# A change to a kernel

A Trainium2 kernel in Tile for eight cores. Each change is traced through the code before it is run; then its result is given, and at the end why.

## The inputs

From the reference program:

~~~python
D_MODEL = 1024
BATCH = 1
SEQ = 512
DEPTH = 1
ATT_GROUPS = ((128, 1), (512, 4), (2048, 16))
N_ATT_GROUPS = 3
ATT_HEADS_PER_GROUP = 4
ATT_HEAD_DIM = 128
N_ATT_HEADS = N_ATT_GROUPS * ATT_HEADS_PER_GROUP
ATT_GROUP_WIDTH = ATT_HEADS_PER_GROUP * ATT_HEAD_DIM
ATT_BLOCK = 128
ML_HEADS = 8
ML_QK_DIM = 64
ML_V_DIM = 128
ML_QK_WIDTH = ML_HEADS * ML_QK_DIM
ML_V_WIDTH = ML_HEADS * ML_V_DIM
ML_CHUNK = 64
CONV_WIDTH = 4
D_FF = 4 * D_MODEL
N_BUCKETS = 32
MAX_DISTANCE = 2048
N_BRANCHES = 2
EPS = 1e-6
IN_SPLITS = (
    N_ATT_GROUPS * ATT_GROUP_WIDTH,
    N_ATT_GROUPS * ATT_GROUP_WIDTH,
    N_ATT_GROUPS * ATT_GROUP_WIDTH,
    ML_QK_WIDTH,
    ML_QK_WIDTH,
    ML_V_WIDTH,
    ML_V_WIDTH,
    ML_HEADS,
    ML_HEADS,
    N_BRANCHES * D_MODEL,
)
D_IN = sum(IN_SPLITS)
kernel_name = 'hybrid_dilated_attn_mlstm_block'
_drawn_inputs = setup_float32
def setup_float32(seed: int = 0) -> dict:
    key = jax.random.key(0)
    ks = jax.random.split(key, 20)
    f32 = jnp.float32
    def w(k, shape, fan_in, gain=1.0):
        return jax.random.normal(k, shape, f32) * (gain * fan_in ** -0.5)
    def gain_vec(k, shape):
        return 1.0 + 0.02 * jax.random.normal(k, shape, f32)
    gate_bias_offset = jnp.stack([jnp.zeros((ML_HEADS,), f32),
                                  jnp.linspace(3.0, 6.0, ML_HEADS, dtype=f32)])
    return {
        'x': jax.random.normal(ks[0], (BATCH, SEQ, D_MODEL), f32),
        'c': jax.random.normal(ks[1], (BATCH, D_MODEL), f32),
        'w_ada': w(ks[2], (DEPTH, D_MODEL, 6 * D_MODEL), D_MODEL, 0.5),
        'b_ada': 0.02 * jax.random.normal(ks[3], (DEPTH, 6 * D_MODEL), f32),
        'norm1_g': gain_vec(ks[4], (DEPTH, D_MODEL)),
        'norm2_g': gain_vec(ks[5], (DEPTH, D_MODEL)),
        'w_in': w(ks[6], (DEPTH, D_MODEL, D_IN), D_MODEL),
        'b_if': gate_bias_offset + 0.1 * jax.random.normal(ks[7], (DEPTH, 2, ML_HEADS), f32),
        'conv_w': w(ks[8], (DEPTH, CONV_WIDTH, 2 * ML_QK_WIDTH), CONV_WIDTH),
        'conv_b': 0.02 * jax.random.normal(ks[9], (DEPTH, 2 * ML_QK_WIDTH), f32),
        'q_norm_g': gain_vec(ks[10], (DEPTH, ATT_HEAD_DIM)),
        'k_norm_g': gain_vec(ks[11], (DEPTH, ATT_HEAD_DIM)),
        'rel_bias': 0.5 * jax.random.normal(ks[12], (N_BUCKETS, N_ATT_HEADS), f32),
        'mlstm_norm_g': gain_vec(ks[13], (DEPTH, ML_V_WIDTH)),
        'w_att_out': w(ks[14], (DEPTH, ATT_GROUP_WIDTH, D_MODEL), ATT_GROUP_WIDTH),
        'w_ml_out': w(ks[15], (DEPTH, ML_V_WIDTH, D_MODEL), ML_V_WIDTH),
        'w_out': w(ks[16], (DEPTH, D_MODEL, D_MODEL), D_MODEL),
        'w_ff1': w(ks[17], (DEPTH, D_MODEL, D_FF), D_MODEL),
        'w_ff2': w(ks[18], (DEPTH, D_FF, D_MODEL), D_FF),
    }
def setup_float32(seed=0):
    import zlib
    import numpy as np
    out = dict(_drawn_inputs(seed))
    spreads = {}
    factors = {'norm1_g': 8.0,
     'norm2_g': 6.129,
     'conv_b': 64.0,
     'q_norm_g': 8.0,
     'k_norm_g': 8.0,
     'rel_bias': 4.803,
     'mlstm_norm_g': 38.786}
    for name, (base, spread) in spreads.items():
        noise = np.random.default_rng([zlib.crc32(name.encode()), seed]).standard_normal(out[name].shape)
        drawn = base * np.exp(spread * noise) if base else spread * noise
        out[name] = __import__('jax').numpy.asarray(drawn.astype(out[name].dtype))
    for name, factor in factors.items():
        out[name] = (out[name] * factor).astype(out[name].dtype)
    return out
def setup_inputs():
    return {k: jnp.asarray(v).astype(jnp.bfloat16) for k, v in setup_float32(0).items()}
~~~

## The kernel

This version passes the check below.

~~~python
import math
import numpy as np
import ml_dtypes
from concourse import mybir
import concourse.bass as bass
BF = mybir.dt.bfloat16
F32 = mybir.dt.float32
AF = mybir.ActivationFunctionType
OP = mybir.AluOpType
AX = mybir.AxisListType
GROUPS = [list(range(8))]
ALL = ("core_a", "core_b", "hbm")
NEG = -1.0e30
EPS = 1e-6
LAG = 4
O_AQ, O_AK, O_AV, O_MQ, O_MK, O_MV, O_MO, O_MI, O_G = 0, 1536, 3072, 4608, 5120, 5632, 6656, 7680, 7696
def input_shard_spec():
    return {
        "x": (None, ALL, None),
        "c": (None, ALL),
        "w_ada": (None, ALL, None),
        "w_att_out": (None, None, ALL),
        "w_ml_out": (None, None, ALL),
        "w_out": (None, None, ALL),
        "w_ff1": (None, None, ALL),
        "w_ff2": (None, ALL, None),
    }
def _bucket(dist):
    d = np.maximum(dist, 16).astype(np.float32)
    large = 16 + (np.log(d / np.float32(16)) / np.float32(math.log(2048 / 16)) * np.float32(16)).astype(np.int32)
    large = np.minimum(large, 31)
    return np.where(dist < 16, dist, large)
def _onehot():
    oh = np.zeros((33, 1536), np.float32)
    def put(f, delta, dil, ok):
        if ok:
            oh[int(_bucket(np.array(delta * dil))), f] = 1.0
        else:
            oh[32, f] = NEG
    for f in range(1024):
        d = 512 - f
        put(f, d, 1, 0 <= d <= 128)
    for f in range(256):
        d = 128 - f
        put(1024 + f, d, 4, 0 <= d <= 127)
        put(1280 + f, d // 4, 16, 0 <= d <= 127 and d % 4 == 0)
    return oh.astype(ml_dtypes.bfloat16)
def kernel(tc, ins, outs):
    nc = tc.nc
    out = outs[0]
    V, A, P, T, SP = nc.vector, nc.scalar, nc.gpsimd, nc.tensor, nc.sync
    pid = nc.partition_id()
    hh = pid // 2
    pp = pid % 2
    oh_d = nc.inline_tensor(_onehot(), name="oh_const")
    wrow_d = nc.dram_tensor("wrow_scratch", [1536], BF)
    w_in = ins["w_in"][0].rearrange("(k p) c -> p k c", p=128)
    with tc.sbuf_pool(name="dst", bufs=1) as db, \
            tc.sbuf_pool(name="sb", bufs=1) as sb, \
            tc.psum_pool(name="ps", bufs=7) as pp_ps, \
            tc.sbuf_pool(name="rot", bufs=2) as rot:
        def ps(shape, dt=F32, name="ps"):
            return pp_ps.tile(shape, dt, name=name, tag="ps")
        def ps1(shape, name):
            return pp_ps.tile(shape, F32, name=name, tag="px", bufs=1)
        def f32t(name):
            return rot.tile([128, 512], F32, name=name, tag="f32t", bufs=8)
        g1 = db.tile([128, 8, 16], F32, name="g1")
        ug = [db.tile([128, 4, 8, 64], BF, name=f"ug{i}") for i in range(2)]
        xT = db.tile([128, 8, 64], BF, name="xT")
        g2 = db.tile([128, 8, 32], F32, name="g2")
        h_all = [db.tile([128, 8, 256], BF, name=f"h_all{i}") for i in range(2)]
        att_all = [db.tile([128, 8, 128], BF, name=f"att_all{i}") for i in range(2)]
        ym_all = [db.tile([128, 8, 128], BF, name=f"ym_all{i}") for i in range(4)]
        xs_all = [db.tile([128, 8, 128], BF, name=f"xs_all{i}") for i in range(4)]
        ss_all = [db.tile([128, 512], BF, name=f"ss_all{i}") for i in range(2)]
        fr = [db.tile([128, 8, 128], BF, name=f"fr{j}") for j in range(3)]
        og = [db.tile([128, 8, 128], BF, name=f"og{j}") for j in range(3)]
        PIECES = ((0, 64), (64, 96), (96, 128))
        fl = [db.tile([128, 8, hi - lo], BF, name=f"fl{h}") for h, (lo, hi) in enumerate(PIECES)]
        ol = db.tile([128, 8, 128], BF, name="ol")
        dsts = [g1] + ug + [xT, g2] + h_all + att_all + ym_all + xs_all + ss_all + fr + og + fl + [ol]
        cc_cm = tc.collective(replica_groups=GROUPS, shared_outs=[d[:] for d in dsts], sems=len(dsts) + 1)
        cc = cc_cm.__enter__()
        sem_of = {id(d): cc.sems[i] for i, d in enumerate(dsts)}
        def gather(dst, src, pat="R p f -> S p R f"):
            cc.remote_dma_broadcast_einops(dst[:], src, remote_sem=sem_of[id(dst)], repeat=pat, sizes={"b": 8} if pat == SPREAD else None)
            cc.wait_inc(sem_of[id(dst)], 16, acquire=[dst[:]])
        def gather_cols(dst, src, sem, lo, hi):
            cc.remote_dma_broadcast_einops(dst[:, :, lo:hi], src, remote_sem=sem, repeat="R p f -> S p R f")
            cc.wait_inc(sem, 16, acquire=[dst[:, :, lo:hi]])
        SPREAD = "R (q b) f -> S (R q) b f"
        def alltoall(dst, src):
            cc.remote_dma_broadcast_einops(dst[:], src, remote_sem=sem_of[id(dst)], rearrange="R p S f -> S p R f")
            cc.wait_inc(sem_of[id(dst)], 16, acquire=[dst[:]])
        def sigmoid(dst, src):
            V.tensor_scalar(dst, src, -40.0, None, OP.max)
            A.activation(dst, dst, AF.Exp, scale=-1.0)
            A.activation(dst, dst, AF.Ln, bias=1.0)
            A.activation(dst, dst, AF.Exp, scale=-1.0)
        def warm(n):
            pwm = ps1([128, 512], "pwm")
            for _ in range(n):
                T.matmul(pwm[:], lhsT=ones_b[:, 0:128], rhs=ones_b[:], start=True, stop=True)
        ET = mybir.EngineType
        front = tc.manual_schedule(engines={ET.PE, ET.DVE, ET.Activation, ET.Pool, ET.SP})
        front.__enter__()
        ccol = sb.tile([128, 1], BF, name="ccol")
        A.dma_start(out=ccol[:], in_=ins["c"].rearrange("a p -> p a"))
        A.preload_act_table_set("natural_log_exp_and_others")
        xsh = sb.tile([64, 1024], BF, name="xsh")
        SP.dma_start(out=xsh[:], in_=ins["x"][0])
        wada1 = sb.tile([128, 2048], BF, name="wada1", tag="W4")
        wd = SP.dma_start(out=wada1[:], in_=ins["w_ada"][0, :, 0:2048])
        rows = sb.tile([64, 128], BF, name="rows")
        A.dma_start(out=rows[0:8, :], in_=ins["norm1_g"][0].rearrange("(k p) -> k p", p=128))
        A.dma_start(out=rows[16:64, :], in_=ins["b_ada"][0].rearrange("(k p) -> k p", p=128))
        A.dma_start(out=rows[8:16, :], in_=ins["norm2_g"][0].rearrange("(k p) -> k p", p=128))
        chain = [wd]
        def wload(dst, src, after=None):
            i = SP.dma_start(out=dst, in_=src)
            d = after if after is not None else (chain[-LAG] if len(chain) >= LAG else None)
            if d is not None:
                tc.add_manual_dep(i.ins, d.ins.name, mybir.DependencyInfo(mybir.DependencyClass.Sync, mybir.DependencyReason.DATA), reason="pace")
            chain.append(i)
            return i
        wqk = sb.tile([128, 8, 128], BF, name="wqk")
        wload(wqk[:, :, 0:64], w_in[:, :, bass.ds(pid * 64 + O_MQ, 64)])
        wload(wqk[:, :, 64:128], w_in[:, :, bass.ds(pid * 64 + O_MK, 64)])
        relt = sb.tile([32, 12], BF, name="relt")
        SP.dma_start(out=relt[:], in_=ins["rel_bias"][:, :])
        oh = sb.tile([33, 1536], BF, name="oh", tag="O3")
        SP.dma_start(out=oh[:], in_=oh_d[:, :])
        wmm = sb.tile([128, 8, 144], BF, name="wmm")
        SP.dma_start(out=wmm[:, 0:4, 0:128], in_=w_in[:, 0:4, bass.ds(pid * 128 + O_MV, 128)])
        rowb = sb.tile([128, 128], BF, name="rowb")
        V.memset(rowb[:], 0.0)
        bown = sb.tile([128, 2], BF, name="bown")
        V.memset(bown[:], 0.0)
        bif = sb.tile([1, 16], BF, name="bif")
        SP.dma_start(out=rowb[0:1, :], in_=ins["q_norm_g"][:, :])
        SP.dma_start(out=rowb[1:2, :], in_=ins["k_norm_g"][:, :])
        SP.dma_start(out=rowb[2:3, :], in_=ins["mlstm_norm_g"][:, bass.ds(pid * 128, 128)])
        SP.dma_start(out=rowb[3:7, :].rearrange("r (h c) -> r h c", h=2),
                    in_=ins["conv_w"][0].rearrange("r (h c) -> r h c", h=2)[:, :, bass.ds(pid * 64, 64)])
        SP.dma_start(out=rowb[7:8, :].rearrange("r (h c) -> r h c", h=2),
                    in_=ins["conv_b"].rearrange("r (h c) -> r h c", h=2)[:, :, bass.ds(pid * 64, 64)])
        SP.dma_start(out=bif[:], in_=ins["b_if"].rearrange("a b c -> a (b c)"))
        zer = sb.tile([128, 4], F32, name="zer")
        V.memset(zer[:], 0.0)
        ones_b = sb.tile([128, 512], BF, name="ones_b")
        V.memset(ones_b[:], 1.0)
        eps = sb.tile([128, 1], F32, name="eps")
        V.memset(eps[:], EPS)
        ones_f = sb.tile([128, 128], F32, name="ones_f")
        V.memset(ones_f[:], 1.0)
        own1 = sb.tile([128, 1], F32, name="own1")
        V.tensor_copy(own1[:], ones_f[:, bass.ds(pid, 1)])
        tri = sb.tile([128, 128], BF, name="tri")
        V.memset(tri[:], 0.0)
        idb = sb.tile([128, 128], BF, name="idb")
        P.affine_select(idb[:], ones_b[:, 0:128], pattern=[[1, 128]], compare_op=OP.is_equal, fill=0.0, base=0, channel_multiplier=-1)
        idr = sb.tile([128, 128], BF, name="idr")
        P.affine_select(idr[:], ones_b[:, 0:128], pattern=[[1, 128]], compare_op=OP.is_equal, fill=0.0, base=-127, channel_multiplier=1)
        idf = sb.tile([128, 128], F32, name="idf")
        P.affine_select(idf[:], ones_f[:], pattern=[[1, 128]], compare_op=OP.is_equal, fill=0.0, base=0, channel_multiplier=-1)
        warm(6)
        ss = sb.tile([64, 2], F32, name="ss")
        sq = sb.tile([64, 1024], BF, name="sq")
        A.activation(sq[:, 0:512], xsh[:, 0:512], AF.Square, accum_out=ss[:, 0:1])
        V.tensor_tensor_reduce(sq[:, 512:1024], xsh[:, 512:1024], xsh[:, 512:1024], 1.0, 0.0, OP.mult, OP.add, ss[:, 1:2])
        cf = sb.tile([128, 2], F32, name="cf")
        P.tensor_copy(cf[:, 0:1], ccol[:])
        P.tensor_scalar(cf[:, 1:2], cf[:, 0:1], -40.0, None, OP.max)
        P.affine_select(tri[:], tri[:], pattern=[[1, 128]], compare_op=OP.is_ge, fill=-1.0, base=0, channel_multiplier=-1)
        zrow = sb.tile([1, 512], F32, name="zrow")
        P.memset(zrow[:], 0.0)
        cFp = sb.tile([128, 4, 33], F32, name="cFp")
        P.memset(cFp[:], 0.0)
        sel = sb.tile([97, 128], BF, name="sel")
        P.memset(sel[:], 0.0)
        for q in range(4):
            P.memset(sel[32 * q:32 * q + 1, :], 1.0)
        selM = sb.tile([97, 128], BF, name="selM")
        P.memset(selM[:], 0.0)
        for q in range(2):
            P.memset(selM[32 * q:32 * q + 1, :], 1.0)
        relx = sb.tile([33, 3, 1], BF, name="relx")
        P.memset(relx[32:33, :, :], 1.0)
        rs1 = sb.tile([64, 1], F32, name="rs1")
        V.tensor_tensor(rs1[:], ss[:, 0:1], ss[:, 1:2], OP.add)
        A.activation(cf[:, 1:2], cf[:, 1:2], AF.Exp, scale=-1.0)
        A.activation(rs1[:], rs1[:], AF.Ln, scale=1.0 / 1024, bias=eps[0:64, :])
        A.activation(cf[:, 1:2], cf[:, 1:2], AF.Ln, bias=1.0)
        A.activation(rs1[:], rs1[:], AF.Exp, scale=-0.5)
        A.activation(cf[:, 1:2], cf[:, 1:2], AF.Exp, scale=-1.0)
        xn = sb.tile([64, 1024], BF, name="xn")
        V.tensor_scalar(xn[:, 0:512], xsh[:, 0:512], rs1[:], None, OP.mult)
        sc = sb.tile([128, 1], BF, name="sc")
        V.tensor_tensor(sc[:], cf[:, 0:1], cf[:, 1:2], OP.mult)
        V.tensor_scalar(xn[:, 512:1024], xsh[:, 512:1024], rs1[:], None, OP.mult)
        warm(2)
        us = sb.tile([128, 8, 64], BF, name="us")
        pts = []
        def own_tr(h):
            pt = ps([128, 4, 64], BF, "pt")
            for k in range(4):
                T.transpose(pt[:, k, :], xn[:, 512 * h + 128 * k:512 * h + 128 * k + 128], idb[0:64, 0:64])
            pts.append(pt)
        pa = ps([128, 16], F32, "pa")
        for b in range(16):
            T.matmul(pa[:, b:b + 1], lhsT=wada1[:, 128 * b:128 * b + 128], rhs=sc[:], start=True, stop=True)
        own_tr(0)
        own_tr(1)
        a1l = sb.tile([128, 16], F32, name="a1l")
        a1i = V.tensor_copy(a1l[:], pa[:])
        V.tensor_copy(us[:, 0:4, :], pts[0][:])
        gather(g1, a1l[:])
        gather(ug[0], us[:, 0:4, :], "R p k f -> S p k R f")
        ui = A.activation(us[:, 4:8, :], pts[1][:], AF.Copy)
        gather(ug[1], us[:, 4:8, :], "R p k f -> S p k R f")
        lneps = sb.tile([128, 1], F32, name="lneps")
        V.memset(lneps[:], math.log(EPS))
        tiny = sb.tile([128, 1], F32, name="tiny")
        V.memset(tiny[:], 1e-18)
        mean_b = sb.tile([128, 128], BF, name="mean_b")
        V.memset(mean_b[:], 1.0 / 128)
        MF = sb.tile([97, 512], BF, name="MF")
        P.memset(MF[:], 0.0)
        bigm = sb.tile([128, 4, 128], BF, name="bigm")
        P.memset(bigm[:], -NEG)
        P.affine_select(bigm[:], bigm[:], pattern=[[0, 4], [-1, 128]], compare_op=OP.is_gt, fill=0.0, base=0, channel_multiplier=1)
        mqT = sb.tile([128, 512], BF, name="mqT")
        mkT = sb.tile([128, 512], BF, name="mkT")
        P.memset(mqT[64:128, :], 0.0)
        P.memset(mkT[64:128, :], 0.0)
        for t in ss_all:
            P.memset(t[:], 0.0)
        pv = ps([128, 64], BF, "pv")
        T.transpose(pv[:], rows[:], idb[0:64, 0:64])
        vec = sb.tile([128, 64], F32, name="vec")
        V.tensor_copy(vec[:], pv[:])
        pxT = ps([128, 8, 64], BF, "pxT")
        for k in range(8):
            T.transpose(pxT[:, k, :], xsh[:, 128 * k:128 * k + 128], idb[0:64, 0:64])
        warm(8)
        xr = sb.tile([128, 8, 64], BF, name="xr")
        A.activation(xr[:], pxT[:], AF.Copy)
        ada = sb.tile([128, 6, 8], F32, name="ada")
        def ada_finish(lo, hi, src):
            v = ada[:, lo:hi, :].rearrange("p v k -> p (v k)")
            V.tensor_reduce(v, src[:].rearrange("p r f -> p f r"), AX.X, OP.add)
            V.tensor_tensor(v, v, vec[:, 16 + 8 * lo:16 + 8 * hi], OP.add)
        ada_finish(0, 2, g1)
        a1 = sb.tile([128, 8], F32, name="a1")
        V.scalar_tensor_tensor(a1[:], ada[:, 1, :], 1.0, vec[:, 0:8], OP.add, OP.mult)
        for g in range(3):
            V.tensor_copy(relx[0:32, g, :], relt[:, bass.ds(hh + 4 * g, 1)])
        wrow = sb.tile([1, 1536], BF, name="wrow", tag="R3")
        pws = []
        for n, (g, lo, hi) in enumerate(((0, 0, 512), (0, 512, 1024), (1, 1024, 1280), (2, 1280, 1536))):
            pw = ps([1, 512], F32, "pw")
            T.matmul(pw[:, 0:hi - lo], lhsT=relx[:, g, :], rhs=oh[:, lo:hi], start=True, stop=True)
            pws.append((pw, lo, hi))
        for k in range(8):
            v = ug[k // 4][:, k % 4, :, :]
            if k not in (1, 7):
                V.tensor_scalar(v, v, a1[:, k:k + 1], ada[:, 0, k:k + 1], OP.mult, OP.add)
            else:
                A.activation(v, v, AF.Identity, scale=a1[:, k:k + 1], bias=ada[:, 0, k:k + 1])
        wload(wmm[:, :, 128:144], w_in[:, :, O_MI:O_MI + 16], ui)
        wload(wmm[:, 4:8, 0:128], w_in[:, 4:8, bass.ds(pid * 128 + O_MV, 128)], ui)
        wak = [sb.tile([128, 8, 128], BF, name=f"wak{g}") for g in range(3)]
        waq = [sb.tile([128, 8, 128], BF, name=f"waq{g}") for g in range(3)]
        wv0 = sb.tile([128, 8, 128], BF, name="wv0")
        def wk_load(g, after=None):
            wload(wak[g][:], w_in[:, :, bass.ds(hh * 128 + O_AK + 512 * g, 128)], after)
        def wq_load(g, after=None):
            wload(waq[g][:], w_in[:, :, bass.ds(hh * 128 + O_AQ + 512 * g, 128)], after)
        wk_load(0)
        wq_load(0)
        def ut(k, lo=0, hi=8):
            return ug[k // 4][:, k % 4, lo:hi, :].rearrange("p r f -> p (r f)")
        uo = sb.tile([128, 8, 2, 128], BF, name="uo")
        for k in range(8):
            P.tensor_copy(uo[:, k, :, :], ut(k).rearrange("p (i r) -> p r i", r=4)[:, bass.ds(pp * 2, 2), :])
        for n in (1, 2, 3):
            pw, lo, hi = pws[n]
            last_a = A.activation(wrow[:, lo:hi], pw[:, 0:hi - lo], AF.Copy)
        for i in range(2):
            V.tensor_copy(bown[0:1, i:i + 1], bif[:, bass.ds(pid + 8 * i, 1)])
        last_v = V.tensor_copy(wrow[:, 0:512], pws[0][0][:])
        SP.dma_start(out=wrow_d.ap().rearrange("(p f) -> p f", p=1), in_=wrow[:])
        wload(wv0[:], w_in[:, :, bass.ds(hh * 128 + O_AV, 128)])
        alltoall(xT, xr[:])
        warm(1)
        front.__exit__(None, None, None)
        behind = [tc.issue_after(last_v.ins), tc.issue_after(last_a.ins)]
        for b in behind:
            b.__enter__()
        ms = tc.manual_schedule(engines={ET.PE, ET.SP, ET.DVE, ET.Activation})
        ms.__enter__()
        wk_load(1)
        wq_load(1)
        wk_load(2)
        wq_load(2)
        Tb = sb.tile([128, 513], BF, name="Tb")
        SP.dma_start(out=Tb[:], in_=bass.AP(tensor=wrow_d, offset=3 - pp * 2, ap=[[4, 128], [1, 513]]))
        Tb1 = sb.tile([128, 256], BF, name="Tb1")
        for g in (1, 2):
            src = bass.AP(tensor=wrow_d, offset=1024 + 256 * (g - 1) + 1, ap=[[1, 128], [1, 128]])
            SP.dma_start(out=Tb1[:, 128 * (g - 1):128 * g], in_=src)
        wmo = sb.tile([128, 8, 128], BF, name="wmo")
        wload(wmo[:], w_in[:, :, bass.ds(pid * 128 + O_MO, 128)])
        wav = sb.tile([128, 8, 256], BF, name="wav")
        for g in range(2):
            wload(wav[:, :, 128 * g:128 * g + 128], w_in[:, :, bass.ds(hh * 128 + O_AV + 512 * (g + 1), 128)])
        wg = [sb.tile([128, 8, 128], BF, name=f"wg{i}") for i in range(2)]
        for i in range(2):
            wload(wg[i][:], w_in[:, :, bass.ds(pid * 128 + O_G + 1024 * i, 128)])
        wada2 = sb.tile([128, 4096], BF, name="wada2", tag="C8")
        wload(wada2[:], ins["w_ada"][0, :, 2048:6144])
        wmlo = sb.tile([128, 8, 128], BF, name="wmlo")
        wload(wmlo[:], ins["w_ml_out"][0].rearrange("(p k) c -> p k c", p=128))
        wao = sb.tile([128, 4, 128], BF, name="wao")
        wload(wao[:], ins["w_att_out"][0].rearrange("(k p) c -> p k c", p=128))
        wo = sb.tile([128, 8, 128], BF, name="wo")
        wload(wo[:], ins["w_out"][0].rearrange("(p k) c -> p k c", p=128))
        wf1 = sb.tile([128, 8, 512], BF, name="wf1")
        wf2 = sb.tile([128, 4, 1024], BF, name="wf2")
        def wf1_load(lo, hi, after=None):
            wload(wf1[:, lo:hi, :], ins["w_ff1"][0].rearrange("(k p) c -> p k c", p=128)[:, lo:hi, :], after)
        wf1_load(0, 2)
        wf1_load(2, 4)
        def wf2_load(q, after=None):
            wload(wf2[:, q:q + 1, :], ins["w_ff2"][0].rearrange("(k p) c -> p k c", p=128)[:, q:q + 1, :], after)
        pq = ps([128, 512], F32, "pq")
        for k in range(8):
            T.matmul(pq[:], lhsT=wqk[:, k, :], rhs=ut(k), start=(k == 0), stop=(k == 7))
        mv = sb.tile([128, 4, 128], BF, name="mv")
        gl = sb.tile([128, 2, 4], F32, name="gl")
        for j in range(4):
            if j == 2:
                pvb = ps([128, 128], BF, "pvb")
                T.transpose(pvb[:], rowb[:], idb[:])
                vecb = sb.tile([128, 8], F32, name="vecb")
                V.tensor_copy(vecb[:], pvb[:, 0:8])
                bifb = sb.tile([128, 2], F32, name="bifb")
                pb = ps([128, 2], F32, "pb")
                T.matmul(pb[:], lhsT=ones_b[:, 0:128], rhs=bown[:], start=True, stop=True)
                V.tensor_copy(bifb[:], pb[:])
                qg = sb.tile([128, 1], F32, name="qg")
                V.tensor_scalar(qg[:], vecb[:, 0:1], 128 ** -0.5, None, OP.mult)
                cv = f32t("cv")
                A.activation(cv[:], pq[:], AF.Identity, scale=vecb[:, 6:7], bias=vecb[:, 7:8])
            pj = ps([128, 144], F32, "pj")
            for k in range(8):
                T.matmul(pj[:], lhsT=ut(k, 2 * j, 2 * j + 2), rhs=wmm[:, k, :], start=(k == 0), stop=(k == 7))
            V.tensor_copy(gl[:, :, j:j + 1], pj[:, 128:144].rearrange("p (a b) -> p a b", b=8)[:, :, bass.ds(pid, 1)])
            A.activation(mv[:, j, :], pj[:, 0:128], AF.Copy)
        li = sb.tile([128, 4], F32, name="li")
        V.tensor_scalar(li[:], gl[:, 0, :], bifb[:, 0:1], None, OP.add)
        zf = sb.tile([128, 4], F32, name="zf")
        V.tensor_scalar(zf[:], gl[:, 1, :], bifb[:, 1:2], None, OP.add)
        az = sb.tile([128, 4], F32, name="az")
        A.activation(az[:], zf[:], AF.Abs)
        A.activation(az[:], az[:], AF.Exp, scale=-1.0)
        A.activation(az[:], az[:], AF.Ln, bias=1.0)
        def conv(d):
            V.scalar_tensor_tensor(cv[:, d:512], pq[:, 0:512 - d], vecb[:, 6 - d:7 - d], cv[:, d:512], OP.mult, OP.add)
        conv(1)
        pre = sb.tile([128, 2, 4], F32, name="pre")
        V.scalar_tensor_tensor(pre[:, 0, :], zf[:], 0.0, az[:], OP.min, OP.subtract)
        V.tensor_tensor_scan(pre[:, 1, :], pre[:, 0, :], zer[:], 0.0, OP.add, OP.add)
        preb = sb.tile([128, 2, 2, 4], BF, name="preb")
        V.tensor_copy(preb[:, 0], pre[:])
        V.tensor_tensor(preb[:, 1], pre[:], preb[:, 0], OP.subtract)
        conv(2)
        conv(3)
        def uown(k):
            return uo[:, k, :, :].rearrange("p r i -> p (r i)")
        kg = vecb[:, 1:2]
        kh, qh = [None] * 3, [None] * 3
        def proj(w, pt, n, lo=0, hi=8):
            for k in range(lo, hi):
                T.matmul(pt, lhsT=w[:, k, :], rhs=ut(k) if n == 512 else uown(k), start=(k == 0), stop=(k == 7))
            return pt
        def square(s2, pt):
            A.activation(s2, pt, AF.Square)
        def rnorm(s2, n, pr=None):
            pr = ps([128, 512], F32, "pr") if pr is None else pr
            T.matmul(pr[:, 0:n], lhsT=mean_b[:], rhs=s2[:, 0:n], start=True, stop=True)
            r = f32t("rn")
            A.activation(r[:, 0:n], pr[:, 0:n], AF.Ln, bias=eps[:])
            A.activation(r[:, 0:n], r[:, 0:n], AF.Exp, scale=-0.5)
            return r
        def kfin(g, pt, r):
            n = 512 if g == 0 else 256
            kh[g] = sb.tile([128, n], BF, name=f"kh{g}")
            V.scalar_tensor_tensor(kh[g][:], pt, kg, r, OP.mult, OP.mult)
        def qfin(g, pt, r):
            qh[g] = sb.tile([128, 256], BF, name=f"qh{g}")
            v = [t.rearrange("p (r i) -> p r i", r=2) for t in (qh[g][:], pt, r)]
            V.scalar_tensor_tensor(v[0][:, :, ::-1], v[1], qg[:], v[2], OP.mult, OP.mult)
        def s2t():
            return rot.tile([128, 512], BF, name="s2")
        s2a = s2t()
        b0 = ps([128, 512], F32, "pk")
        b1 = ps([128, 512], F32, "pk")
        pk0 = proj(wak[0], b0[:], 512)
        square(s2a[:], pk0)
        s2b = s2t()
        pq0 = proj(waq[0], b1[:, 0:256], 256)
        square(s2b[:, 0:256], pq0)
        pF = ps([128, 4], F32, "pF")
        for i in range(2):
            T.matmul(pF[:], lhsT=tri[:], rhs=preb[:, i, 0, :], start=(i == 0), stop=False)
            T.matmul(pF[:], lhsT=ones_b[:, 0:128], rhs=preb[:, i, 1, :], start=False, stop=(i == 1))
        V.tensor_copy(cFp[:, :, 32:33], pF[:].rearrange("p (j a) -> p j a", a=1))
        V.tensor_tensor(cFp[:, :, 0:1], li[:].rearrange("p (j a) -> p j a", a=1), cFp[:, :, 32:33], OP.subtract)
        ev = f32t("ev")
        V.tensor_scalar(ev[:], cv[:], -40.0, None, OP.max)
        rk0 = rnorm(s2a, 512)
        v0 = sb.tile([128, 4, 128], BF, name="v0")
        pv0 = ps([128, 4, 128], F32, "pv0")
        rowp = ps([33, 512], F32, "rowp")
        for j in range(4):
            for k in range(8):
                T.matmul(pv0[:, j, :], lhsT=ut(k, 2 * j, 2 * j + 2), rhs=wv0[:, k, :], start=(k == 0), stop=(k == 7))
            if j == 0:
                for i in range(4):
                    T.transpose(rowp[:, 128 * i:128 * i + 128], cFp[:, i, :], idf[:])
        A.activation(ev[:], ev[:], AF.Exp, scale=-1.0)
        A.activation(ev[:], ev[:], AF.Ln, bias=1.0)
        Mr = sb.tile([1, 512], F32, name="Mr")
        V.tensor_tensor_scan(Mr[:], rowp[0:1, :], zrow[:], 0.0, OP.max, OP.max)
        A.activation(MF[0:1, :], Mr[:], AF.Copy)
        A.activation(MF[64:65, :], rowp[32:33, :], AF.Copy)
        kfin(0, pk0, rk0[:])
        V.tensor_tensor(MF[32:33, :], Mr[:], MF[0:1, :], OP.subtract)
        A.activation(ev[:], ev[:], AF.Exp, scale=-1.0)
        V.tensor_tensor(MF[96:97, :], rowp[32:33, :], MF[64:65, :], OP.subtract)
        P.tensor_tensor(mqT[0:64, :], cv[0:64, :], ev[0:64, :], OP.mult)
        V.tensor_copy(v0[:], pv0[:])
        V.tensor_tensor(mkT[0:64, :], cv[64:128, :], ev[64:128, :], OP.mult)
        pk1 = proj(wak[1], b1[:, 256:512], 256)
        square(s2b[:, 256:512], pk1)
        b2 = ps([128, 512], F32, "pk")
        pq1 = proj(waq[1], b2[:, 0:256], 256, 0, 3)
        pM = ps([128, 512], F32, "pM")
        T.matmul(pM[:], lhsT=selM[0:65, :], rhs=MF[0:65, :], start=True, stop=True)
        pMd = ps([128, 512], F32, "pMd")
        T.matmul(pMd[:], lhsT=selM[0:65, :], rhs=MF[0:65, :], start=True, stop=False)
        T.matmul(pMd[:], lhsT=idb[:], rhs=bigm[:].rearrange("p a b -> p (a b)"), start=False, stop=True)
        Dm = sb.tile([128, 4, 512], F32, name="Dm", tag="D8")
        def decay(j):
            A.activation(Dm[:, j, 128 * j:128 * j + 128], pMd[:, 128 * j:128 * j + 128], AF.Exp, scale=-1.0, bias=cFp[:, j, 0:1])
            if j < 3:
                A.activation(Dm[:, j, 128 * j + 128:512], pM[:, 128 * j + 128:512], AF.Exp, scale=-1.0, bias=cFp[:, j, 0:1])
        decay(0)
        r1 = rnorm(s2b, 512)
        s2c = s2t()
        proj(waq[1], pq1, 256, 3, 8)
        pm = ps1([128, 512], "pm")
        T.matmul(pm[:], lhsT=sel[:], rhs=MF[:], start=True, stop=True)
        em = f32t("em")
        V.tensor_scalar(em[:], pm[:], -40.0, None, OP.max)
        qfin(0, pq0, r1[:, 0:256])
        kfin(1, pk1, r1[:, 256:512])
        for j in range(1, 4):
            decay(j)
        pk2 = proj(wak[2], b2[:, 256:512], 256)
        square(s2c[:], b2[:])
        wT = sb.tile([128, 4, 512], BF, name="wT", tag="W4")
        def ml_mm(pS, j, o):
            T.matmul(pS[:, o:o + 512 - 128 * j], lhsT=mkT[:, 128 * j:128 * j + 128], rhs=mqT[:, 128 * j:512], start=True, stop=True)
        def ml_w(pS, j, o):
            V.scalar_tensor_tensor(wT[:, j, 128 * j:512], pS[:, o:o + 512 - 128 * j], 0.125, Dm[:, j, 128 * j:512], OP.mult, OP.mult)
        attT = sb.tile([128, 2, 128], BF, name="attT")
        pe2 = sb.tile([128, 2, 768], BF, name="pe2", tag="O3")
        peT2 = sb.tile([128, 2, 6, 128], BF, name="peT2", tag="R3")
        scores, dgs = [], []
        def att_s0(rr, p0):
            mx = sb.tile([128, 3], F32, name=f"mx{rr}")
            s = sb.tile([128, 768], F32, name=f"s{rr}")
            V.tensor_tensor_reduce(s[:, 0:512], p0[:], Tb[:, 1 - rr:513 - rr], 1.0, NEG, OP.add, OP.max, mx[:, 0:1])
            return s, mx
        def att_scores(rr, s0mx):
            s, mx = s0mx
            V.tensor_tensor_reduce(s[:, 512:768], p1s[:, rr, :], Tb1[:], 1.0, NEG, OP.add, OP.max, mx[:, 1:2])
            V.tensor_scalar(mx[:, 2:3], mx[:, 0:1], mx[:, 1:2], -1.0, OP.max, OP.mult)
            ls = sb.tile([128, 2], F32, name=f"ls{rr}")
            scores.append((s, mx, ls))
        def att_exp(rr):
            s, mx, ls = scores[rr]
            A.activation(pe2[:, rr, :], s[:], AF.Exp, bias=mx[:, 2:3], accum_out=ls[:, 0:1])
        def att_norm(rr):
            ls = scores[rr][2]
            V.reciprocal(ls[:, 1:2], ls[:, 0:1])
        def att_diag(rr):
            ls = scores[rr][2]
            dg = sb.tile([128, 128], BF, name=f"dg{rr}")
            V.tensor_scalar(dg[:], idr[:], ls[:, 1:2], None, OP.mult)
            dgs.append(dg)
        def att_tr(rr):
            dg = dgs[rr]
            pe = pe2[:, rr, :]
            peT = peT2[:, rr, :, :]
            pt0 = ps([128, 512], F32, "pt0")
            for t in range(4):
                T.matmul(pt0[:, 128 * t:128 * t + 128], lhsT=pe[:, 128 * t:128 * t + 128], rhs=dg[:], start=True, stop=True)
            V.tensor_copy(peT[:, 0:4, :].rearrange("p a b -> p (a b)"), pt0[:])
            pt1 = ps([128, 256], F32, "pt1")
            for t in range(2):
                T.matmul(pt1[:, 128 * t:128 * t + 128], lhsT=pe[:, 512 + 128 * t:640 + 128 * t], rhs=dg[:], start=True, stop=True)
            A.activation(peT[:, 4:6, :].rearrange("p a b -> p (a b)"), pt1[:], AF.Copy)
        def att_pv(rr, copy):
            po = ps([128, 128], F32, "po")
            for t in (4, 5, 0, 1, 2, 3):
                lv = v0[:, t, :] if t < 4 else v12[:, rr, 128 * (t - 4):128 * (t - 4) + 128]
                T.matmul(po[:], lhsT=lv, rhs=peT2[:, rr, t, :], start=(t == 4), stop=(t == 3))
            copy(attT[:, rr, :], po[:])
        def s1_mm(rr):
            sl = slice(128 * rr, 128 * rr + 128)
            for g in (1, 2):
                T.matmul(p1s[:, rr, 128 * (g - 1):128 * g], lhsT=qh[g][:, sl], rhs=kh[g][:, sl], start=True, stop=True)
        def s0_mm(rr):
            T.matmul(p0[rr][:], lhsT=qh[0][:, 128 * rr:128 * rr + 128], rhs=kh[0][:], start=True, stop=True)
        s2d = s2t()
        b3 = ps([128, 512], F32, "pk")
        pSa = ps([128, 512], F32, "pS")
        pSb = ps([128, 512], F32, "pS")
        b4 = ps([128, 512], F32, "pr")
        pmo = ps([128, 512], F32, "pmo")
        p0 = [ps([128, 512], F32, "s0") for _ in range(2)]
        p1s = ps([128, 2, 256], F32, "s1")
        pd = ps([128, 512], F32, "pd")
        def pmo_mm(lo, hi):
            for k in range(lo, hi):
                T.matmul(pmo[:], lhsT=wmo[:, k, :], rhs=ut(k), start=(k == 0), stop=(k == 7))
        pq2 = proj(waq[2], b3[:, 0:256], 256)
        square(s2d[:, 0:256], pq2)
        ml_mm(pSa, 0, 0)
        ml_mm(pSb, 1, 128)
        ml_mm(pSb, 3, 0)
        ml_w(pSa, 0, 0)
        pSc = ps1([128, 256], "pSc")
        ml_mm(pSc, 2, 0)
        pmo_mm(0, 1)
        T.matmul(b4[:], lhsT=mean_b[:], rhs=s2c[:], start=True, stop=True)
        T.matmul(b3[:, 256:512], lhsT=mean_b[:], rhs=s2d[:, 0:256], start=True, stop=True)
        r2, r3 = f32t("rn"), f32t("rn")
        A.activation(r2[:], b4[:], AF.Ln, bias=eps[:])
        A.activation(r3[:, 0:256], b3[:, 256:512], AF.Ln, bias=eps[:])
        A.activation(r2[:], r2[:], AF.Exp, scale=-0.5)
        A.activation(r3[:, 0:256], r3[:, 0:256], AF.Exp, scale=-0.5)
        ml_w(pSb, 1, 128)
        ml_w(pSb, 3, 0)
        ml_w(pSc, 2, 0)
        pmo_mm(1, 4)
        s0_mm(0)
        qfin(1, pq1, r2[:, 0:256])
        kfin(2, pk2, r2[:, 256:512])
        qfin(2, pq2, r3[:, 0:256])
        s0a = att_s0(0, p0[0])
        A.activation(em[:], em[:], AF.Exp, scale=-2.0, bias=lneps[:])
        pn = ps1([128, 512], "pn")
        for j in range(4):
            T.matmul(pn[:, 128 * j:512], lhsT=mv[:, j, :], rhs=wT[:, j, 128 * j:512], start=(j == 0), stop=(j == 3))
        for j in range(4):
            T.matmul(pd[:, 128 * j:512], lhsT=ones_b[:, 0:128], rhs=wT[:, j, 128 * j:512], start=(j == 0), stop=(j == 3))
        n2 = sb.tile([128, 512], BF, name="n2")
        A.activation(n2[:], pn[:], AF.Square)
        den = f32t("den")
        A.activation(den[:], pd[:], AF.Square, scale=math.sqrt(EPS))
        pmo_mm(4, 6)
        s1_mm(0)
        s1_mm(1)
        s0_mm(1)
        att_scores(0, s0a)
        att_exp(0)
        s0b = att_s0(1, p0[1])
        att_scores(1, s0b)
        att_exp(1)
        pmo_mm(6, 8)
        pms = ps([128, 512], F32, "pms")
        T.matmul(pms[:], lhsT=mean_b[:], rhs=n2[:], start=True, stop=True)
        emo = f32t("emo")
        v12 = sb.tile([128, 2, 256], BF, name="v12")
        def att_v(rr):
            pv2 = ps([128, 256], F32, "pv2")
            for k in range(8):
                T.matmul(pv2[:], lhsT=uo[:, k, rr, :], rhs=wav[:, k, :], start=(k == 0), stop=(k == 7))
            return pv2
        att_norm(0)
        V.tensor_scalar(emo[:], pmo[:], -40.0, None, OP.max)
        att_diag(0)
        V.tensor_tensor(den[:], den[:], em[:], OP.max)
        pv2a = att_v(0)
        A.activation(v12[:, 0, :], pv2a[:], AF.Copy)
        A.activation(emo[:], emo[:], AF.Exp, scale=-1.0)
        pv2b = att_v(1)
        A.activation(v12[:, 1, :], pv2b[:], AF.Copy)
        att_norm(1)
        V.scalar_tensor_tensor(den[:], den[:], 1e18, pms[:], OP.min, OP.add)
        att_diag(1)
        A.activation(den[:], den[:], AF.Ln, bias=tiny[:])
        att_tr(0)
        A.activation(emo[:], emo[:], AF.Ln, bias=1.0)
        pa2 = ps([128, 32], F32, "pa2")
        for b in range(32):
            T.matmul(pa2[:, b:b + 1], lhsT=wada2[:, 128 * b:128 * b + 128], rhs=sc[:], start=True, stop=True)
        a2l = sb.tile([128, 32], F32, name="a2l")
        V.tensor_copy(a2l[:], pa2[:])
        gather(g2, a2l[:])
        eg_att = sb.tile([128, 512], F32, name="eg_att")
        eg_ml = sb.tile([128, 512], F32, name="eg_ml")
        def gate_mm(i, pg, lo, hi):
            for k in range(lo, hi):
                T.matmul(pg[:], lhsT=wg[i][:, k, :], rhs=ut(k), start=(k == 0), stop=(k == 7))
        pg0 = ps([128, 512], F32, "pg")
        gate_mm(0, pg0, 0, 1)
        att_tr(1)
        gate_mm(0, pg0, 1, 2)
        att_pv(0, lambda o, i: A.activation(o, i, AF.Copy))
        gather(att_all[0], attT[:, 0, :])
        gate_mm(0, pg0, 2, 3)
        V.scalar_tensor_tensor(emo[:], den[:], 0.5, emo[:], OP.mult, OP.add)
        A.activation(emo[:], emo[:], AF.Exp, scale=-1.0)
        att_pv(1, V.tensor_copy)
        gather(att_all[1], attT[:, 1, :])
        HALF = (slice(0, 256), slice(256, 512))
        hT = sb.tile([128, 512], BF, name="hT")
        for h, hs in enumerate(HALF):
            hi_ = V.scalar_tensor_tensor(hT[:, hs], pn[:, hs], vecb[:, 2:3], emo[:, hs], OP.mult, OP.mult)
            gather(h_all[h], hT[:, hs], SPREAD)
        for lo, hi in ((4, 6), (6, 8)):
            wf1_load(lo, hi, hi_)
        def sig2(dst, src, first=HALF):
            groups = (HALF,) if first is HALF else (first, HALF[1:])
            for hs in [hs for g in groups for hs in g]:
                V.tensor_scalar(dst[:, hs], src[:, hs], -40.0, None, OP.max)
            for g in groups:
                for kw in (dict(func=AF.Exp, scale=-1.0), dict(func=AF.Ln, bias=1.0), dict(func=AF.Exp, scale=-1.0)):
                    for hs in g:
                        A.activation(dst[:, hs], dst[:, hs], **kw)
        gate_mm(0, pg0, 3, 8)
        sig2(eg_att, pg0)
        sh2 = sb.tile([128, 8], BF, name="sh2")
        ada_finish(2, 6, g2)
        V.tensor_copy(sh2[:], ada[:, 3, :])
        xTf = xT[:].rearrange("p r f -> p (r f)")
        a2f = sb.tile([128, 8], F32, name="a2f")
        V.scalar_tensor_tensor(a2f[:], ada[:, 4, :], 1.0, vec[:, 8:16], OP.add, OP.mult)
        own = sb.tile([128, 4], F32, name="own")
        V.tensor_copy(own[:, 0:1], ada[:, 2, bass.ds(pid, 1)])
        V.tensor_copy(own[:, 3:4], ada[:, 5, bass.ds(pid, 1)])
        V.tensor_copy(own[:, 2:3], a2f[:, bass.ds(pid, 1)])
        V.tensor_tensor(own[:, 1:2], own[:, 0:1], own[:, 2:3], OP.mult)
        late = sb.tile([128, 16, 128], F32, name="late", tag="D8")
        pg1 = ps([128, 512], F32, "pg")
        gate_mm(1, pg1, 0, 8)
        sig2(eg_ml, pg1, (slice(0, 128), slice(128, 256)))
        g2d = late[:, 1, :]
        V.tensor_scalar(g2d, idf[:], own[:, 3:4], None, OP.mult)
        xTa = sb.tile([128, 512], F32, name="xTa", tag="wqk")
        A.activation(xTa[:], xTf, AF.Copy, scale=own[:, 2:3])
        t2 = f32t("t2")
        def tsl(j):
            return slice(128 * j, 128 * j + 128)
        p2 = ps([128, 512], F32, "pya")
        p2v = p2[:].rearrange("p (q r i) -> p r q i", q=2, r=2)
        for rr in range(2):
            for k in range(4):
                T.matmul(p2v[:, rr], lhsT=wao[:, k, :], rhs=att_all[rr][:, 2 * k:2 * k + 2, :], start=(k == 0), stop=(k == 3))
        t1 = f32t("t1")
        def t1_mul(j):
            V.tensor_tensor(t1[:, tsl(j)].rearrange("p (i r) -> p r i", r=4), p2[:].rearrange("p (r i) -> p r i", r=4)[:, :, 32 * j:32 * j + 32],
                            eg_att[:, tsl(j)].rearrange("p (i r) -> p r i", r=4), OP.mult)
        t1_mul(0)
        t1_mul(1)
        for j in range(4):
            p1 = ps([128, 128], F32, "py")
            for k in range(8):
                T.matmul(p1[:], lhsT=wmlo[:, k, :], rhs=h_all[j // 2][:, k, tsl(j % 2)], start=(k == 0), stop=(k == 7))
            V.tensor_tensor(t2[:, tsl(j)], p1[:], eg_ml[:, tsl(j)], OP.mult)
            ym = sb.tile([128, 128], BF, name=f"ym{j}")
            V.tensor_tensor(ym[:], t1[:, tsl(j)], t2[:, tsl(j)], OP.add)
            if 1 <= j < 3:
                t1_mul(j + 1)
            gather(ym_all[j], ym[:], SPREAD)
        pg2 = ps([128, 128], F32, "pg2")
        T.matmul(pg2[:], lhsT=ones_f[:], rhs=g2d, start=True, stop=True)
        g2o = late[:, 0, :]
        V.tensor_copy(g2o, pg2[:])
        pT = ps([128, 4], F32, "pT")
        def shift_mm(f):
            for k in range(8):
                T.matmul(pT[:, f:f + 1], lhsT=wf1[:, k, 128 * f:128 * f + 128], rhs=sh2[:, k:k + 1], start=(k == 0), stop=(k == 7))
        shift_mm(0)
        shift_mm(1)
        x2 = sb.tile([128, 512], F32, name="x2", tag="waq0")
        x2t = sb.tile([128, 4, 128], F32, name="x2t", tag="wak2")
        x2q = sb.tile([128, 512], BF, name="x2q")
        ssl = sb.tile([1, 2, 2, 256], BF, name="ssl", tag="wak1")
        def outproj(j):
            pw2 = ps([128, 128], F32, "pw2")
            for k in range(8):
                T.matmul(pw2[:], lhsT=wo[:, k, :], rhs=ym_all[j][:, k, :], start=(k == 0), stop=(k == 7))
            xs = sb.tile([128, 128], BF, name=f"xs{j}")
            xi = V.scalar_tensor_tensor(xs[:], pw2[:], own[:, 1:2], xTa[:, tsl(j)], OP.mult, OP.add)
            gather(xs_all[j], xs[:])
            V.scalar_tensor_tensor(x2[:, tsl(j)], pw2[:], own[:, 0:1], xTf[:, tsl(j)], OP.mult, OP.add)
            if j < 3:
                x2_sq(j)
            return xi
        def x2_sq(j):
            A.activation(x2q[:, tsl(j)], x2[:, tsl(j)], AF.Square)
        pss = ps1([128, 512], "pss")
        def sumsq(j):
            T.matmul(pss[:, tsl(j)], lhsT=ones_b[:, 0:128], rhs=x2q[:, tsl(j)], start=True, stop=True)
        rb = sb.tile([128, 512], BF, name="rb")
        hd = sb.tile([128, 4, 4, 128], BF, name="hd", tag="W4")
        fo = sb.tile([128, 4, 1024], BF, name="fo", tag="C8")
        def pf_new():
            return [ps([128, 2, 128], F32, "pf") for _ in range(2)]
        def ff1_main(j, pf, lo, hi):
            for f in range(lo, hi):
                for k in range(8):
                    T.matmul(pf[f // 2][:, f % 2, :], lhsT=wf1[:, k, tsl(f)], rhs=xs_all[j][:, k, :], start=(k == 0), stop=(k == 7))
        def ff1(j):
            pf = pf_new()
            ff1_main(j, pf, 0, 4)
            return pf
        def ff1_act(j, pf, mid=[]):
            rl = []
            for h in range(2):
                if h == 1:
                    for o in mid[:1]:
                        o()
                r = rot.tile([128, 2, 128], F32, name="rl")
                V.tensor_tensor(r[:], pf[h][:], rb[:, tsl(j)].rearrange("p (a t) -> p a t", a=1).broadcast_to([128, 2, 128]), OP.mult)
                A.activation(r[:, 0, :], r[:, 0, :], AF.Relu, bias=shT[:, 2 * h:2 * h + 1])
                A.activation(hd[:, j, 2 * h, :], r[:, 0, :], AF.Square)
                rl.append(r[:, 1, :])
            ops = [lambda h=h: V.tensor_scalar(rl[h], rl[h], shT[:, 2 * h + 1:2 * h + 2], 0.0, OP.add, OP.max) for h in range(2)]
            ops += [lambda h=h: V.tensor_tensor(hd[:, j, 2 * h + 1, :], rl[h], rl[h], OP.mult) for h in range(2)]
            for o in mid[1:2] + ops[:1] + mid[2:3] + ops[1:2] + mid[3:] + ops[2:]:
                o()
        def ff2(j):
            pf2 = [ps([128, 512], F32, "pf2") for _ in range(2)]
            cs = [slice(512 * c, 512 * c + 512) for c in range(2)]
            order = [(c, f) for c in range(2) for f in range(4)]
            if j == 0:
                order = [(c, f) for fs in ((0, 1, 2), (3,)) for c in range(2) for f in fs]
            for c, f in order:
                T.matmul(pf2[c][:], lhsT=hd[:, j, f, :], rhs=wf2[:, f, cs[c]], start=(f == 0), stop=(f == 3))
            for c in range(2):
                if c == 1 and j < 1:
                    V.tensor_copy(fo[:, j, cs[c]], pf2[c][:])
                else:
                    A.activation(fo[:, j, cs[c]], pf2[c][:], AF.Copy)
            alltoall(fr[j], fo[:, j, :].rearrange("p (s c) -> p s c", s=8))
        def ff2_last(h):
            lo, hi = PIECES[h]
            w = hi - lo
            pf2 = ps([128, 8, w], F32, "pf2")
            for f in (0, 2, 1, 3):
                T.matmul(pf2[:], lhsT=hd[:, 3, f, :], rhs=wf2[:, f, :].rearrange("p (s c) -> p s c", s=8)[:, :, lo:hi],
                         start=(f == 0), stop=(f == 3))
            fh = fo[:, 3, 8 * lo:8 * hi].rearrange("p (s c) -> p s c", s=8)
            if h == 1:
                A.activation(fh, pf2[:], AF.Copy)
            else:
                V.tensor_copy(fh, pf2[:])
            alltoall(fl[h], fh)
        def final_last(h):
            lo, hi = 64 * h, 64 * h + 64
            pz = ps([128, 64], F32, "pz")
            for p in ((0,), (1, 2))[h]:
                for r in range(8):
                    T.matmul(pz[:, PIECES[p][0] - lo:PIECES[p][1] - lo], lhsT=idb[:], rhs=fl[p][:, r, :], start=(r == 0), stop=(r == 7))
            ob = sb.tile([128, 64], BF, name=f"obl{h}")
            zg = late[:, 7, lo:hi]
            return (lambda: V.tensor_tensor(zg, pz[:], g2o[:, lo:hi], OP.mult),
                    lambda: V.tensor_tensor(ob[:], zg, x2t[:, 3, lo:hi], OP.add),
                    lambda: gather_cols(ol, ob[:], cc.sems[len(dsts) - 1 + h], lo, hi))
        def final_steps(j):
            ob = sb.tile([128, 128], BF, name=f"ob{j}")
            zg = late[:, 4 + j, :]
            if j < 2:
                pz = late[:, 2 + j, :]
            else:
                pzt = ps([128, 128], F32, "pz")
                pz = pzt[:]
                for r in range(8):
                    T.matmul(pz, lhsT=idb[:], rhs=fr[j][:, r, :], start=(r == 0), stop=(r == 7))
            gated = [lambda: V.tensor_tensor(zg, pz, g2o, OP.mult),
                     lambda: V.tensor_tensor(ob[:], zg, x2t[:, j, :], OP.add)]
            if j == 0:
                z4 = late[:, 8:12, :]
                P.tensor_tensor(z4, fr[j][:, 0:4, :], fr[j][:, 4:8, :], OP.add)
                P.tensor_tensor(z4[:, 0:2, :], z4[:, 0:2, :], z4[:, 2:4, :], OP.add)
                gated = [lambda: V.tensor_tensor(pz, z4[:, 0, :], z4[:, 1, :], OP.add)] + gated
            elif j == 1:
                z2 = late[:, 12:13, :]
                P.tensor_tensor(z2, fr[j][:, 0:1, :], fr[j][:, 1:2, :], OP.add)
                P.tensor_tensor(z2, z2, fr[j][:, 2:3, :], OP.add)
                gated = [lambda: V.tensor_reduce(pz, fr[j][:, 3:8, :].rearrange("p r c -> p c r"), AX.X, OP.add),
                         lambda: V.tensor_tensor(pz, pz, z2[:, 0, :], OP.add)] + gated
            return gated, ob
        def final(j):
            steps, ob = final_steps(j)
            for o in steps:
                o()
            return ob
        def final_send(j, ob):
            gather(og[j], ob[:])
            return SP.dma_start(out=out[0, 128 * j:128 * j + 128, :], in_=og[j][:].rearrange("p r f -> p (r f)"))
        def ss_send(h):
            hs = slice(256 * h, 256 * h + 256)
            A.activation(ssl[:, h, 0, :], pss[0:1, hs], AF.Copy)
            i = V.tensor_tensor(ssl[:, h, 1, :], pss[0:1, hs], ssl[:, h, 0, :], OP.subtract)
            d = ss_all[h]
            cc.remote_dma_broadcast_einops(d[0:8, :], ssl[:, h].rearrange("p a f -> p (a f)"), remote_sem=sem_of[id(d)], repeat="R p f -> S (R p) f")
            cc.wait_inc(sem_of[id(d)], 16, acquire=[d[:]])
            return i
        def norm(h):
            pst = ps([128, 256], F32, "pst")
            for n in range(2):
                T.matmul(pst[:], lhsT=ones_b[:, 0:128], rhs=ss_all[h][:, 256 * n:256 * n + 256], start=(n == 0), stop=(n == 1))
            rs2 = f32t("rs2")
            A.activation(rs2[:, 0:256], pst[:], AF.Ln, scale=1.0 / 1024, bias=eps[:])
            A.activation(rb[:, 256 * h:256 * h + 256], rs2[:, 0:256], AF.Exp, scale=-0.5)
        ms.__exit__(None, None, None)
        ms = tc.manual_schedule(engines={ET.PE, ET.SP, ET.DVE, ET.Activation, ET.Pool})
        ms.__enter__()
        outproj(0)
        shift_mm(2)
        outproj(1)
        shift_mm(3)
        shT = sb.tile([128, 4], F32, name="shT")
        A.activation(shT[:], pT[:], AF.Copy)
        outproj(2)
        sumsq(0)
        outproj(3)
        sumsq(1)
        si = ss_send(0)
        x2_sq(3)
        for q in range(2):
            wf2_load(q, si)
        pf0 = pf_new()
        ff1_main(0, pf0, 0, 3)
        sumsq(2)
        sumsq(3)
        si2 = ss_send(1)
        for q in range(2, 4):
            wf2_load(q, si2)
        ff1_main(0, pf0, 3, 4)
        norm(0)
        pf1 = pf_new()
        ff1_main(1, pf1, 0, 4)
        ff1_act(0, pf0)
        ff1_act(1, pf1)
        norm(1)
        def x2_tr(lo, hi):
            px2 = ps([128, 128 * (hi - lo)], F32, "px2")
            for j in range(lo, hi):
                i = T.transpose(px2[:, tsl(j - lo)], x2[:, tsl(j)], idf[:])
                first = i if j == lo else first
            A.activation(x2t[:, lo:hi, :].rearrange("p a b -> p (a b)"), px2[:], AF.Copy)
            return first
        x2_tr(0, 2)
        ff2(0)
        pf2_ = ff1(2)
        ff1_act(2, pf2_)
        ob0 = final(0)
        ff2(1)
        final_send(0, ob0)
        pf3 = ff1(3)
        steps, ob1 = final_steps(1)
        ff1_act(3, pf3, steps)
        gather(og[1], ob1[:])
        ff2(2)
        for h in range(3):
            ff2_last(h)
        xi_ = x2_tr(2, 4)
        st1 = SP.dma_start(out=out[0, 128:256, :], in_=og[1][:].rearrange("p r f -> p (r f)"))
        tc.add_manual_dep(st1.ins, xi_.ins.name, mybir.DependencyInfo(mybir.DependencyClass.Sync, mybir.DependencyReason.DATA), reason="pace")
        steps, ob2 = final_steps(2)
        l0, l1 = final_last(0), final_last(1)
        steps[0]()
        steps[1]()
        final_send(2, ob2)
        l0[0]()
        l1[0]()
        for l in (l0, l1):
            l[1]()
            l[2]()
        SP.dma_start(out=out[0, 384:512, :], in_=ol[:].rearrange("p r f -> p (r f)"))
        ms.__exit__(None, None, None)
        for b in reversed(behind):
            b.__exit__(None, None, None)
        cc_cm.__exit__(None, None, None)
~~~

## The check

Each version is built for the chip and then run in the instruction-level simulator with its race detector on. The run must end, and the outputs must be finite and agree with the reference within bounds. A version can fail by a data race, a semaphore race, a deadlock, NaN or inf, wrong values, a read of memory that it has not written, or a refusal by the build. The simulator fills memory that was never written with NaN and refuses most reads of bytes that still belong to an earlier tile. Tile gives a tile its slot at its first write; tiles of one tag take their slots in the order in which the code first writes them, while other ready work may be reordered; a deadlock over slots is found when the kernel is built.

## Change 1, to the kernel above

~~~diff
--- before.py
+++ after.py
@@ -227,9 +227,6 @@
         V.memset(mean_b[:], 1.0 / 128)
         MF = sb.tile([97, 512], BF, name="MF")
         P.memset(MF[:], 0.0)
-        bigm = sb.tile([128, 4, 128], BF, name="bigm")
-        P.memset(bigm[:], -NEG)
-        P.affine_select(bigm[:], bigm[:], pattern=[[0, 4], [-1, 128]], compare_op=OP.is_gt, fill=0.0, base=0, channel_multiplier=1)
         mqT = sb.tile([128, 512], BF, name="mqT")
         mkT = sb.tile([128, 512], BF, name="mkT")
         P.memset(mqT[64:128, :], 0.0)
@@ -449,14 +446,11 @@
         pq1 = proj(waq[1], b2[:, 0:256], 256, 0, 3)
         pM = ps([128, 512], F32, "pM")
         T.matmul(pM[:], lhsT=selM[0:65, :], rhs=MF[0:65, :], start=True, stop=True)
-        pMd = ps([128, 512], F32, "pMd")
-        T.matmul(pMd[:], lhsT=selM[0:65, :], rhs=MF[0:65, :], start=True, stop=False)
-        T.matmul(pMd[:], lhsT=idb[:], rhs=bigm[:].rearrange("p a b -> p (a b)"), start=False, stop=True)
         Dm = sb.tile([128, 4, 512], F32, name="Dm", tag="D8")
         def decay(j):
-            A.activation(Dm[:, j, 128 * j:128 * j + 128], pMd[:, 128 * j:128 * j + 128], AF.Exp, scale=-1.0, bias=cFp[:, j, 0:1])
-            if j < 3:
-                A.activation(Dm[:, j, 128 * j + 128:512], pM[:, 128 * j + 128:512], AF.Exp, scale=-1.0, bias=cFp[:, j, 0:1])
+            d = Dm[:, j, 128 * j:128 * j + 128]
+            A.activation(Dm[:, j, 128 * j:512], pM[:, 128 * j:512], AF.Exp, scale=-1.0, bias=cFp[:, j, 0:1])
+            P.affine_select(d, d, pattern=[[1, 128]], compare_op=OP.is_ge, fill=0.0, base=0, channel_multiplier=-1)
         decay(0)
         r1 = rnorm(s2b, 512)
         s2c = s2t()
~~~

### Trace

1. The diff, in order.
- Hunk 1 removes `bigm` ([128,4,128] BF, SBUF), its `P.memset` and its `P.affine_select`.
- Hunk 2a removes `pMd`, one tile of PSUM tag "ps" (7 slots), with its two matmuls.
- Hunk 2b changes `decay(j)`. One ACTIVATE now writes `Dm[:, j, 128*j:512]` from `pM`, and a Pool `affine_select` then rewrites the diagonal 128x128 block in place.

2. Are any users of the removed names left? After its own in-place `P.affine_select`, `bigm` was read only by the second `pMd` matmul, and `pMd` only by `decay`. Both readers are gone. `idb`, `selM`, `MF` and `NEG` have other uses. Closed.

3. Does the smaller count of "ps" tiles upset the slots? Around `pM` the live tiles include `b1` and `b2`, and can include `pv0` and `rowp`. `pMd` was one more. It is never a source that a later instruction needs, and taking it away lowers the demand before `rnorm(s2b, 512)` asks for its `pr`. No wait is left without its increment, since Tile makes the semaphores. No deadlock is found here.

4. Is the mask the same triangle? The old `bigm` kept 1e30 where p - i > 0 and put 0 elsewhere, so sources later than the target were suppressed. The new select keeps where i - p >= 0 and fills 0.0 for p > i. The trips j=0 (columns 0:128), j=1 (128:256) and j=3 (384:512) each take the square block, and both indices restart at 0. The triangles agree.

5. Is the Pool operand legal, and is it ordered? `Dm` is F32 in SBUF, so the ban on GpSimd in PSUM does not apply. The select reads what ScalarE wrote, and `ml_w` on VectorE reads `Dm[:, j, 128*j:512]` after it. Tile tracks these accesses and inserts the waits. Pool is outside this `manual_schedule` set, but dependencies are still followed. `late` shares tag D8 with `Dm` and is first written after `ml_w` has consumed it. Each core handles its own partitions in place. No race.

6. Are all bytes that are read written? For j=0 the ACTIVATE writes 0:512, for j=1 128:512, for j=2 256:512 and for j=3 384:512. The select and `ml_w` stay inside these ranges. `pM` is fully written by a 512-column matmul. Closed.

7. What does the ACTIVATE write in the triangle before the select runs? It computes exp(a_s - M_t), where a_s = `cFp[:, j, 0]` = li - F and M_t is the running maximum of a from initial value 0 (`V.tensor_tensor_scan(Mr..., 0.0, OP.max, OP.max)`). For t >= s the exponent is at most about 0. For t < s nothing bounds it. The old code added 1e30 to `pMd` before the exponential, so those entries became 0.

8. How large can a_s - M_t be? F is the inclusive running sum of the log forget gate: `tri` holds -1 where column < row, added to the ones-times-prefix product. Each term is min(zf,0) - log(1+exp(-|zf|)).
The inputs scale `norm1_g` by 8. So u has standard deviation near 8, and with `w_in` drawn at fan_in^-0.5 the gate zf has deviation near 8 around a bias of 3 to 6. The mean of max(-zf,0) is then about 1.9 at bias 3 and about 1.05 at bias 6, before the log term. Over 127 steps -F grows by roughly 130 to 240.

9. Take block 0, s=127, t=0. M_0 is max(0, a_0), of the order of 10, and a_127 is about 130 or more, give or take li's deviation of 8. The exponent is well above 88.7, where fp32 exp overflows. The ScalarE pages of the Trainium skill say that range ends go to saturation cubics and that +Inf maps to +Inf; for an fp32 result of e^100 no finite value exists. So `Dm` receives +inf in its diagonal blocks, on every core.

10. Does the inf reach an output? `affine_select` replaces by position, and the p > i entries become 0.0 with no multiplication, so no inf*0 arises. `ml_w` sees finite weights. Final values would match the reference. The inf is therefore on the way only, in the ACTIVATE's own SBUF result. The kernel elsewhere clamps before exponentials (`-40.0, None, OP.max`), which keeps such results finite.

11. Weighing. Races, slots, mask and legality close in steps 3 to 6. The one fault is the unmasked exponential of step 9, which the data makes certain on any schedule. If each instruction's result is held to be finite, the first `decay(0)` fails; if only outputs are, the select hides it. The forecast is inf on the way, at the ACTIVATE in `decay(0)`.

Verdict before the run: it produces NaN or inf (chance of passing: 21 in 100).

### Result

The version produced NaN or inf.

~~~text
concourse.bass_interp.WorkerFailure: Worker process crashed during simulation: 1 (exit code 1), 2 (exit code 1), 3 (exit code 1), 4 (exit code 1), 5 (exit code 1), 6 (exit code 1), 7 (exit code 1), 8 (exit code 1)
Worker 1 raised bass_rust.NonfiniteError: dt.float32@pM_596_set:[[512, 128], [1, 512]]_acted has 3054 nonfinite elements, 4.6600341796875%
(The other workers' errors are in this exception's `raised`, and on stderr.)
~~~

## Trying a fix

Step 9 found this fault, and step 11 placed it in `decay(0)`. The message's [512, 128] by [1, 512] pattern on `pM` fits only that ACTIVATE: 3054 of 65536 elements are 4.66 percent. The exponent needs a bound before `AF.Exp`; taking `OP.max` with `cFp[:, j, 0:1]` supplies it.

~~~diff
--- before.py
+++ after.py
@@ -450,5 +450,6 @@
         def decay(j):
             d = Dm[:, j, 128 * j:128 * j + 128]
-            A.activation(Dm[:, j, 128 * j:512], pM[:, 128 * j:512], AF.Exp, scale=-1.0, bias=cFp[:, j, 0:1])
+            V.tensor_scalar(Dm[:, j, 128 * j:512], pM[:, 128 * j:512], cFp[:, j, 0:1], None, OP.max)
+            A.activation(Dm[:, j, 128 * j:512], Dm[:, j, 128 * j:512], AF.Exp, scale=-1.0, bias=cFp[:, j, 0:1])
             P.affine_select(d, d, pattern=[[1, 128]], compare_op=OP.is_ge, fill=0.0, base=0, channel_multiplier=-1)
         decay(0)
~~~

The exponent becomes a_s - max(M_t, a_s), never above 0, so the exponential stays at or below 1. Kept entries have M_t >= a_s up to rounding of the split maximum, so their values hold. No tile is added. The new VectorE instructions depend only on earlier ones, so no cycle is seen. The remaining risk is the in-place Pool select, which the first run never reached. Chance of passing: 88 in 100.

The patched version passed the check.

The pass confirms that the bounded exponent stays finite and that the in-place Pool select after it runs clean; the patched version was not run on a chip. The patch cures the fault and keeps the change. It gives up ScalarE's direct read of `pM`: each `decay(j)` exponential now waits for VectorE. The columns right of the diagonal block were already bounded, so a clamp of the block `d` alone would be another place to mend.

## Why change 1 failed

The rule comes from the message: an activation's result must be finite, whatever a later select does with it. Before the change, the second matmul into `pMd` added `bigm` (1e30) for every p > i ahead of the exponential, so those entries became 0.

By the code, the failing version's `affine_select` replaces the overflowed entries by position before `ml_w` reads them. That was not run, here or on a chip.

The trace in hindsight. The forecast was right. Step 9 decided it, with step 7 supplying the missing bound for t < s; both hold. One clause of step 3 is wrong as written: `pMd` was a source for a later instruction in the original, since `decay` read it, as step 2 says. It is unneeded only because the change points `decay` at `pM`; the conclusion about slots does not depend on that clause. The first run settles the doubt left in steps 10 and 11: the intermediate activation result is itself checked, so the later select does not save the run. The sizes in steps 8 and 9 are estimates from the drawn inputs; the message confirms nonfinite values but not those magnitudes. The patched version passed with the select still after the exponential, which bears out steps 3 to 6 on slots, mask, order and written bytes.

To carry over. When a mask moves from before an exponential to after it, check whether the entries to be masked have a bounded exponent, because the checker tests the activation's own result before any select.
